# A change to a kernel

A Trainium2 kernel in Tile. Each change is traced through the code before it is run; then its result is given, and at the end why.

## The inputs

From the reference program:

~~~python
D_MODEL = 2048
BATCH = 1
SEQ = 256
DEPTH = 1
POOL_WIDTH = D_MODEL // 2
POOL_WINDOWS = (2, 4, 8, 16)
POOL_GROUPS = len(POOL_WINDOWS)
POOL_GROUP_DIM = POOL_WIDTH // POOL_GROUPS
SB_HEAD_DIM = 128
SB_HEADS = (D_MODEL // 2) // SB_HEAD_DIM
SB_WIDTH = SB_HEADS * SB_HEAD_DIM
N_BRANCHES = 2
IN_WIDTH = POOL_WIDTH + 3 * SB_WIDTH + N_BRANCHES * D_MODEL
D_FF = 4 * D_MODEL
Q_BLOCK = 128
N_MOD = 6
EPS = 1e-6
ATTN_WIDTH = D_MODEL // 2
ATTN_HEAD_DIM = 128
ATTN_HEADS = ATTN_WIDTH // ATTN_HEAD_DIM
DILATED_BRANCHES = ((128, 1), (512, 4), (2048, 16))
ROPE_THETA = 500000.0
ROPE_DIM = ATTN_HEAD_DIM // 4
HG_WIDTH = D_MODEL - ATTN_WIDTH
HG_EXPAND = 128
HG_HEADS = HG_WIDTH // HG_EXPAND
HG_CHUNK = 64
MIX_WIDTH = ATTN_WIDTH + HG_WIDTH
IN_COLS = 3 * ATTN_WIDTH + 4 * HG_WIDTH
D_FF_2 = 4 * D_MODEL
_drawn_inputs = setup_inputs
def setup_inputs(seed=0):
    out = dict(first_inputs(seed))
    for name, value in second_inputs(seed + 1).items():
        if name != "x":
            out[name + "_2"] = value
    return out
def setup_inputs(seed=0):
    import zlib
    import numpy as np
    out = dict(_drawn_inputs(seed))
    spreads = {}
    factors = {'norm1_w': 5.295,
     'q_norm_w': 8.0,
     'k_norm_w': 8.0,
     'pool_scale': 3.775,
     'norm1_w_2': 4.807,
     'q_norm_w_2': 8.0,
     'k_norm_w_2': 8.0,
     'attn_out_norm_w_2': 36.458,
     'hg_lb_logits_2': 8.0,
     'hg_norm_w_2': 8.0,
     'norm2_w_2': 11.031,
     'norm2_w': 3.852}
    for name, (base, spread) in spreads.items():
        noise = np.random.default_rng([zlib.crc32(name.encode()), seed]).standard_normal(out[name].shape)
        drawn = base * np.exp(spread * noise) if base else spread * noise
        out[name] = __import__('jax').numpy.asarray(drawn.astype(out[name].dtype))
    for name, factor in factors.items():
        out[name] = (out[name] * factor).astype(out[name].dtype)
    return out
~~~

## The kernel

This version passes the check below. Parts that the changes do not touch are left out, as marked.

~~~python
import math
from contextlib import ExitStack
import numpy as np
import concourse.bass as bass
import concourse.tile as tile
from concourse import mybir
F32 = mybir.dt.float32
F32R = mybir.dt.float32r
BF16 = mybir.dt.bfloat16
I32 = mybir.dt.int32
U8 = mybir.dt.uint8
AF = mybir.ActivationFunctionType
ALU = mybir.AluOpType
AX = mybir.AxisListType
PSUM = bass.MemoryType.PSUM
P = 128
D = 2048
S = 256
KD = D // P
NH = 8
EPS = 1e-6
NEG = -1.0e30
WINDOWS = (2, 4, 8, 16)
TWO_PI = (6.28125, float(np.float32(127 * 2.0 ** -16)),
          float(np.float32(2 * math.pi - 6.28125 - 127 * 2.0 ** -16)))
RAWB = 4
HLB = 4
LOOK = 3
ADAB = 2
_PK = {}
# ... lines 31 to 37 left out
NPK = _n
class Seg:
    def __init__(self, lhs, ks, end=None, tag="acc", end_tt=None, tail=2):
        self.lhs, self.ks, self.end, self.tag, self.end_tt = lhs, list(ks), end, tag, end_tt
        self.tail = tail if end_tt else 0
        self.acc = None
        self.left = [len(self.ks)] * 2
def lag(n):
    for _ in range(n):
        yield
class Net:
    def __init__(self, ctx, tc, A):
        self.ctx, self.tc, self.nc, self.A = ctx, tc, tc.nc, A
        mk = lambda name, bufs, **kw: ctx.enter_context(tc.tile_pool(name=name, bufs=bufs, **kw))
        self.fix = mk("fix", 1)
        self.rawp = mk("rawp", RAWB)
# ... lines 54 to 56 left out
        self.t2p = mk("t2p", 4)
# ... lines 58 to 60 left out
        self.fix.tile([P, 96], F32, tag="pad0", name="pad")
# ... lines 62 to 73 left out
        self.raw = {}
# ... lines 75 to 77 left out
    def phase(self, **pools):
        self.scope.close()
        for name, bufs in pools.items():
            setattr(self, name, self.scope.enter_context(self.tc.tile_pool(name=name, bufs=bufs)))
    def pk(self, name, j=0, n=None):
        c, w = _PK[name]
        return self.pkt[:, c + j:c + j + (w if n is None else n)]
    def t2(self, shape=(P, 512), dt=F32, name="t2"):
        return self.t2p.tile(list(shape), dt, tag="t2", name=name)
    def ms(self, shape=(P, 512), dt=F32):
        return self.psp.tile(list(shape), dt, tag="ms", name="ms")
    def tables(self, which):
        if self.set_now != which:
            self.set_now = which
            self.nc.scalar.preload_act_table_set(
                {"exp": "natural_log_exp_and_others", "sig": "sigmoid_and_others", "silu": "silu_and_others"}[which])
    def at(self, sub, f):
        self.pre_pe.setdefault(sub, []).append(f)
    def spawn(self, gen):
        self.side.append(gen)
    def add_block(self, src, units):
        b = self.nblk
        self.nblk += 1
        self.queue.append(("w", b, src))
        self.subs.append((b, 0, units[:2]))
        self.subs.append((b, 1, units[2:]))
        return 2 * b
    def add_seg(self, srcs, seg):
        first = len(self.subs)
        for i, src in enumerate(srcs):
            self.add_block(src, [(seg, k) for k in seg.ks[4 * i:4 * i + 4]])
        return first
    def add_pair(self, srcs, a, b):
        first = len(self.subs)
        for i, src in enumerate(srcs):
            self.add_block(src, [(g, g.ks[2 * i + j]) for g in (a, b) for j in range(2)])
        return first
    def add_ada(self, item):
        self.queue.append(("a", item[1:], item[0]))
    def add_call(self, f):
        self.queue.append(("f", f, None))
    def pump(self):
        while self.q_dma < len(self.queue):
            kind, what, src = self.queue[self.q_dma]
            if kind == "w":
                if what - self.prepped // 2 >= RAWB:
                    return
                t = self.rawp.tile([P, 4, 512], F32, tag="raw", name="raw")
                self.nc.sync.dma_start(out=t, in_=src)
                self.raw[what] = t
            elif kind == "a":
                if len(self.ada_dma) - self.ada_done >= ADAB:
                    return
                t = self.adap.tile([P, D], F32, tag="ada", name="ada")
                self.nc.sync.dma_start(out=t, in_=src)
                self.ada_dma.append(t)
            self.q_dma += 1
    def ada_product(self, j, mod, cb):
        t = self.ada_dma[self.ada_done]
        self.nc.vector.tensor_tensor_reduce(
            out=t, in0=t, in1=cb(), scale=1.0, scalar=0.0, op0=ALU.mult, op1=ALU.add,
            accum_out=mod[:, j:j + 1])
        self.ada_dma[self.ada_done] = None
        self.ada_done += 1
    def prep_hi(self):
        b, half, _ = self.subs[self.split]
        if half == 0:
            while True:
                kind, what, _ = self.queue[self.q_use]
                self.q_use += 1
# ... lines 148 to 150 left out
                if kind == "a":
                    self.ada_product(*what)
                    self.pump()
                else:
                    what()
        raw = self.raw[b]
        hi = self.hlp.tile([P, 2, 512], F32R, tag="hi", name="hi")
        src = raw[:, 2 * half:2 * half + 2, :]
        self.nc.scalar.copy(hi, src)
        self.hl[self.split] = hi, src
        self.split += 1
    def prep_lo(self):
        hi, src = self.hl[self.prepped]
        lo = self.hlp.tile([P, 2, 512], F32R, tag="lo", name="lo")
        self.nc.vector.tensor_tensor(out=lo, in0=src, in1=hi.bitcast(F32), op=ALU.subtract)
        self.hl[self.prepped] = (hi, lo)
        b, half, _ = self.subs[self.prepped]
        self.prepped += 1
        if half:
            del self.raw[b]
        self.pump()
    def prep_to(self, n):
        while self.prepped < min(n, len(self.subs)):
            if self.split == self.prepped:
                self.prep_hi()
            self.prep_lo()
    def interleave(self, plan):
        where = {}
        for first, step, items in plan:
            for i, it in enumerate(items):
                where.setdefault(first + int(i * step), []).append(it)
        q = self.queue
        self.queue = []
        for e in q:
            if e[0] == "w":
                for it in where.pop(e[1], ()):
                    (self.add_call if callable(it) else self.add_ada)(it)
            self.queue.append(e)
        assert not where
    def step(self):
        for g in list(self.side):
            try:
                next(g)
            except StopIteration:
                self.side.remove(g)
    def run(self):
        self.pump()
        s, n = 0, len(self.subs)
        while s < n:
            seg, norm, m = self.subs[s][2][0][0], self.fresh.get(s), 1
            t, nxt = seg.tail, None
            if norm:
                m = 4
            elif t and seg.left[0] == 2 * t and all(u[0] is seg for i in range(t) for u in self.subs[s + i][2]):
# ... lines 205 to 208 left out
            if m == 1:
                self.step()
            if norm:
                self.prep_to(s + 3)
                norm.stats(1)
            self.prep_to(s + 1 + LOOK)
            todo = []
# ... lines 216 to 218 left out
            if m == 1:
                self.unit(*todo[0][0])
                self.step()
                self.unit(*todo[0][1])
            else:
                for tt in range(2):
                    for i in range(m):
                        self.step()
                        if norm:
                            norm.between(tt, i)
                        if nxt and (tt, i) == (1, 3):
                            nxt.head(0)
                            self.prep_hi()
                            self.pre_end.append(self.prep_hi)
                        for u in todo[i]:
                            self.unit(*u, (tt,))
                        if tt and (norm or nxt and i < 2):
                            self.prep_to(s + m + 1 + i)
            s += m
        while self.side:
            self.step()
    def unit(self, seg, k, hi, lo, tts=(0, 1)):
        if seg.acc is None:
            seg.acc = [self.psp.tile([P, 512], F32, tag=seg.tag, name="acc") for _ in range(2)]
        for tt in tts:
# ... lines 244 to 247 left out
            a = seg.acc[tt]
            self.nc.tensor.matmul(a, xh, hi, start=first, stop=False)
            self.nc.tensor.matmul(a, xh, lo, start=False, stop=False)
            self.nc.tensor.matmul(a, xl, hi, start=False, stop=last)
            if last and seg.end_tt:
                while self.pre_end:
# ... lines 254 to 257 left out
    def act_tiles(self):
        tiles = {}
        def get(i):
            if i not in tiles:
                tiles[i] = self.actp.tile([P, 4, 2, S], F32R, tag="act", name="act")
            return tiles[i]
        return get, self.lhs_of(get)
    def lhs_of(self, get):
        return lambda k, part, tt: get(k // 4)[:, k % 4, part, tt * P:(tt + 1) * P]
    def rstd(self, ss, n, d, out=None):
        nc = self.nc
        w = self.fix.tile([P, 4, n], F32, tag=f"rstd{n}", name="rstd", bufs=2)
        v, r, q, u = (w[:, i, :] for i in range(4))
        self.tables("exp")
        nc.scalar.activation(u, ss, AF.Ln, scale=1.0 / d, bias=self.eps)
        nc.vector.tensor_scalar(out=v, in0=ss, scalar1=1.0 / d, scalar2=EPS, op0=ALU.mult, op1=ALU.add)
        nc.scalar.activation(r, u, AF.Exp, scale=-0.5)
        nc.vector.scalar_tensor_tensor(out=q, in0=r, scalar=-0.5, in1=r, op0=ALU.mult, op1=ALU.mult)
        nc.vector.tensor_tensor(out=q, in0=q, in1=v, op=ALU.mult)
        out = r if out is None else out
        nc.vector.scalar_tensor_tensor(out=out, in0=q, scalar=1.5, in1=r, op0=ALU.add, op1=ALU.mult)
        return out
    def split_to(self, src, dst):
        nc = self.nc
        ps = self.ms([P, 4, P])
        for i in range(4):
            nc.tensor.transpose(ps[:, i, :], src[:, i * P:(i + 1) * P], self.ident)
        nc.scalar.copy(dst[:, :, 0, :], ps)
        nc.vector.tensor_tensor(out=dst[:, :, 1, :], in0=ps, in1=dst[:, :, 0, :].bitcast(F32), op=ALU.subtract)
    def gate_rows(self, col, dst):
        nc = self.nc
        yield from lag(3)
        ps = self.ms([16, P])
        nc.tensor.transpose(ps, col, self.ident)
        row = self.t2([16, P], name="grow")
        nc.scalar.copy(row, ps)
        gd = self.dramp.tile([16, P], F32, tag="gd", name="gd")
        nc.sync.dma_start(out=gd, in_=row)
        yield from lag(3)
        nc.sync.dma_start(out=dst, in_=gd.rearrange("a b -> (a b)").partition_broadcast(P))
    def mod_cols(self, mod, b, j0, name):
        t = self.fix.tile([P, 16], F32, tag="modc", name=name, bufs=4)
        self.nc.vector.tensor_tensor(out=t, in0=mod[:, j0:j0 + 16], in1=self.pk(b, j0, 16), op=ALU.add)
        return t
    def load_c2(self):
        assert self.ada_done == 96
        self.cb = self.fix.tile([P, D], F32, tag="cb", name="cb2")
        self.nc.sync.dma_start(out=self.cb, in_=self.A["c_2"].partition_broadcast(P))
    def silu_c2(self):
        self.tables("silu")
        self.nc.scalar.activation(self.cb, self.cb, AF.Silu)
    def modulate(self, src, dst, a, b):
        nc = self.nc
        h = self.t2([P, S], name="hm")
        nc.scalar.activation(dst[:, 0, :], src, AF.Identity, bias=b, scale=a)
        nc.vector.tensor_scalar(out=h, in0=src, scalar1=a, scalar2=b, op0=ALU.mult, op1=ALU.add)
        nc.vector.tensor_tensor(out=dst[:, 1, :], in0=h, in1=dst[:, 0, :].bitcast(F32), op=ALU.subtract)
    def residual(self, g, a, tt, gate, norm=None):
        nc = self.nc
        x = self.x[:, tt, g * 512:(g + 1) * 512]
        t = self.t2(name="res")
        if norm and g == 3:
            self.tables("exp")
        nc.vector.tensor_tensor(out=t, in0=a, in1=gate[:, g * 512:(g + 1) * 512], op=ALU.mult)
        nc.vector.tensor_tensor(out=x, in0=x, in1=t, op=ALU.add)
        if norm:
            nc.scalar.activation(t, x, AF.Square, accum_out=norm.ss[:, tt, g:g + 1])
            if g == 3 and tt == 0:
                norm.stats(0)
    def ffn(self, w1p, w1, w2, norm, mod, b, ada_base, next_norm=None, out=None):
        nc = self.nc
        first = len(self.subs)
        norm.attach(first)
        st = {}
        def pools():
            self.phase(fp=4, ffp=1)
        self.at(first, pools)
        def ff1_end(ft, g):
            def end(acc):
                f = ft[g] = self.fp.tile([P, 4, 2, S], F32R, tag="f", name="f")
                rs = []
                for tt in range(2):
                    r = self.t2(name="relu")
                    nc.scalar.activation(r, acc[tt], AF.Relu)
                    nc.scalar.activation(r, r, AF.Square)
                    rs.append(r)
                def go():
                    yield from lag(2)
                    for tt in range(2):
                        self.split_to(rs[tt], f[:, :, :, tt * P:(tt + 1) * P])
                self.spawn(go())
            return end
        def make_gate():
            assert self.ada_done >= ada_base + 96
            st["gate"] = self.ffp.tile([P, D], F32, tag="gate", name="gate2")
            col = self.mod_cols(mod, b, 80, "gate2c")
            yield
            yield from self.gate_rows(col, st["gate"])
        def early(g, c):
            def end(acc):
                if "sum" not in st:
                    st["sum"] = self.ffp.tile([P, 2, D], F32, tag="sum", name="fsum")
                cs = slice(g * 512, (g + 1) * 512)
                for tt in range(2):
                    d = st["sum"][:, tt, cs]
                    if c == 0:
                        nc.scalar.copy(d, acc[tt])
                    else:
                        nc.vector.tensor_tensor(out=d, in0=acc[tt], in1=d, op=ALU.add)
                if c == 2:
                    def go():
                        for tt in range(2):
                            yield from lag(2)
                            d, x = st["sum"][:, tt, cs], self.x[:, tt, cs]
                            nc.vector.tensor_tensor(out=d, in0=d, in1=st["gate"][:, cs], op=ALU.mult)
                            nc.vector.tensor_tensor(out=x, in0=x, in1=d, op=ALU.add)
                    self.spawn(go())
            return end
        def late(g):
            def end_tt(a, tt):
                self.residual(g, a, tt, st["gate"], next_norm)
                if out is not None:
                    cs = slice(g * 512, (g + 1) * 512)
                    nc.sync.dma_start(out=out[tt, :, cs], in_=self.x[:, tt, cs])
            return end_tt
        for c in range(4):
            ft = {}
            segs = [Seg(norm.lhs, range(16), ff1_end(ft, g)) for g in range(4)]
            if c == 0:
                self.add_pair([w1p[i] for i in range(8)], *segs[:2])
            else:
                for g in range(2):
                    self.add_seg([w1[4 * c + g, i] for i in range(4)], segs[g])
            for g in (2, 3):
                self.add_seg([w1[4 * c + g, i] for i in range(4)], segs[g])
            if c == 2:
                self.at(len(self.subs) - 24, lambda: self.spawn(make_gate()))
            f_lhs = self.lhs_of(lambda i, ft=ft: ft[i])
            for g in range(4):
                seg = Seg(f_lhs, range(16), early(g, c)) if c < 3 else Seg(f_lhs, range(16), end_tt=late(g), tail=4 if next_norm and g == 3 else 2)
                self.add_seg([w2[c, g, i] for i in range(4)], seg)
    def setup(self):
        nc, fix, A = self.nc, self.fix, self.A
        row = self.mixp.tile([1, 2 * D], F32, tag="B", name="crow")
        nc.sync.dma_start(out=row[:, 0:D], in_=A["c"].unsqueeze(0))
        nc.vector.memset(row[:, D:D + P], 1.0)
        self.cb = fix.tile([P, D], F32, tag="cb", name="cb")
# ... lines 405 to 408 left out
        for i in range(4):
            ps = self.ms()
            nc.tensor.matmul(ps, row[:, D:D + P], row[:, i * 512:(i + 1) * 512], start=True, stop=True)
            self.cbps.append(ps)
        self.x = fix.tile([P, 2, D], F32, tag="x", name="x0")
        for tt in range(2):
            nc.sync.dma_start(out=self.x[:, tt, :], in_=A["x"][tt])
        self.pkt = fix.tile([P, NPK], F32, tag="pk", name="pkt")
        fix.tile([P, 72], F32, tag="pad1", name="pad")
        self.cst = fix.tile([P, 2, P], F32, tag="cst", name="cst")
        nc.sync.dma_start(out=self.cst, in_=A["cst"])
        nc.sync.dma_start(out=self.pkt, in_=A["pk"])
        self.mask = self.t2([P, P], name="mask")
        nc.sync.dma_start(out=self.mask, in_=A["mask"])
        self.ident, self.tri = (self.cst[:, i, :] for i in range(2))
        one = fix.tile([P, 1], F32, tag="one", name="one")
        nc.vector.memset(one, 1.0)
        self.ones = one.to_broadcast([P, P])
        self.eps = fix.tile([P, 1], F32, tag="eps", name="eps")
        nc.vector.memset(self.eps, EPS)
        self.mod1 = fix.tile([P, 96], F32, tag="mod1", name="mod1")
        self.mod2 = fix.tile([P, 96], F32, tag="mod2", name="mod2")
    def setup2(self):
        nc, fix = self.nc, self.fix
        self.mb16 = fix.tile([P, 2, P], BF16, tag="mb16", name="mb16")
        nc.vector.tensor_copy(self.mb16[:, 0, :], self.mask)
        nc.vector.tensor_copy(self.mb16[:, 1, :], self.ident)
        self.wq = fix.tile([P, 4], F32, tag="wq", name="wq")
        sc = 1.0 / math.sqrt(128.0)
        for i, (n, f) in enumerate((("q_norm_w", sc), ("k_norm_w", 1.0), ("q_norm_w_2", sc), ("k_norm_w_2", 1.0))):
            nc.vector.tensor_scalar(out=self.wq[:, i:i + 1], in0=self.pk(n), scalar1=f, scalar2=None, op0=ALU.mult)
    def block1(self):
        nc, A = self.nc, self.A
        mp = self.mixp
        mod = self.mod1
        cb1 = lambda: self.cb
        ada = [(A["ada1"][j], j, mod, cb1) for j in range(96)]
        get, h_lhs = self.act_tiles()
        wb = self.fix.tile([P, 16], F32, tag="sA", name="wb", bufs=2)
        st = {}
        x = self.x
        tot = self.fix.tile([P, 2], F32, tag="sstot", name="sstot", bufs=2)
        junk = mp.tile([P, D], F32, tag="u", name="junk")
        for tt in range(2):
# ... lines 453 to 460 left out
        xT = mp.tile([P, KD, S], F32, tag="B", name="xT")
        for tt in range(2):
            for c in range(4):
                ps = self.ms([P, 4, P])
                for i in range(4):
                    nc.tensor.transpose(ps[:, i, :], x[:, tt, (4 * c + i) * P:(4 * c + i + 1) * P], self.ident)
                nc.scalar.copy(xT[:, 4 * c:4 * c + 4, tt * P:(tt + 1) * P], ps)
        self.at(6, self.setup2)
        def h_tile(k):
            sAB = self.fix.tile([P, 2], F32, tag="sAB", name="sAB", bufs=2)
            nc.vector.tensor_scalar(out=sAB[:, 0:1], in0=mod[:, 16 + k:17 + k], scalar1=self.pk("norm1_w", k, 1),
                                    scalar2=wb[:, k:k + 1], op0=ALU.mult, op1=ALU.add)
            nc.vector.tensor_tensor(out=sAB[:, 1:2], in0=mod[:, k:k + 1], in1=self.pk("b_ada", k, 1), op=ALU.add)
            self.modulate(xT[:, k, :], get(k // 4)[:, k % 4, :, :], sAB[:, 0:1], sAB[:, 1:2])
        def need(k):
            self.add_ada(ada[k])
            self.add_ada(ada[16 + k])
            self.add_call(lambda: h_tile(k))
        u = mp.tile([P, 2, 1024], F32, tag="u", name="u")
        v = mp.tile([P, 2, 1024], F32, tag="v", name="v")
        qkT, m, pT, oT = [], {}, {}, {}
        place = {}
        def part(key):
            n, g = key
            if n in "uv":
                return (u if n == "u" else v)[:, :, g * 512:(g + 1) * 512]
            if n == "ga":
                if key not in place:
                    place[key] = mp.tile([P, 2, 512], F32, tag=f"po{g - 2}", name="gap")
                return place[key]
            if "qk" not in place:
                place["qk"] = self.fix.tile([P, 4, 2, 512], F32, tag="x", name="qk")
            return place["qk"][:, 2 * "qk".index(n) + g]
        def mt():
            if "t" not in m:
                m["t"] = mp.tile([P, 2, D], F32, tag="B", name="m")
            return m["t"]
        def gate_a(g, acc):
            self.tables("sig")
            for tt in range(2):
                nc.scalar.activation(mt()[:, tt, g * 512:(g + 1) * 512], acc[tt], AF.Sigmoid)
        def part_end(key, c):
            def end(acc):
                d = part(key)
                for tt in range(2):
                    if c == 0:
                        nc.scalar.copy(d[:, tt, :], acc[tt])
                    else:
                        nc.vector.tensor_tensor(out=d[:, tt, :], in0=acc[tt], in1=d[:, tt, :], op=ALU.add)
# ... lines 510 to 513 left out
                elif key[0] in "qk":
                    if not qkT:
                        qkT.extend(mp.tile([P, NH, S], F32, tag=f"po{i}", name="qkT") for i in range(2))
# ... lines 517 to 524 left out
        held = {("ga", g): Seg(h_lhs, range(16), lambda acc, g=g: gate_a(g, acc), "ms") for g in range(2)}
# ... lines 526 to 551 left out
        def ya_end(g):
            def end(acc):
                for tt in range(2):
                    mm = m["t"][:, tt, g * 512:(g + 1) * 512]
                    nc.vector.tensor_tensor(out=mm, in0=acc[tt], in1=mm, op=ALU.mult)
            return end
# ... lines 558 to 561 left out
        def gb_end(g):
            def end(acc):
                self.tables("sig")
                sgb[g] = []
                for tt in range(2):
                    sg = self.t2(name="sg")
                    nc.scalar.activation(sg, acc[tt], AF.Sigmoid)
                    sgb[g].append(sg)
            return end
        def yb_end(g):
            def end(acc):
                for tt in range(2):
                    mm = m["t"][:, tt, g * 512:(g + 1) * 512]
                    t = sgb[g][tt]
                    nc.vector.tensor_tensor(out=t, in0=acc[tt], in1=t, op=ALU.mult)
                    nc.vector.tensor_tensor(out=mm, in0=mm, in1=t, op=ALU.add)
            return end
        def m_chunk(c):
            d = mget(c)
            for tt in range(2):
                self.split_to(m["t"][:, tt, c * 512:(c + 1) * 512], d[:, :, :, tt * P:(tt + 1) * P])
# ... lines 583 to 595 left out
        def x_again():
            self.x = self.fix.tile([P, 2, D], F32, tag="x", name="x1")
            for tt in range(2):
                nc.sync.dma_start(out=self.x[:, tt, :], in_=A["x"][tt])
        def make_gate():
            assert self.ada_done >= 48
            gate["t"] = mp.tile([P, D], F32, tag="v", name="gate1")
            col = self.mod_cols(mod, "b_ada", 32, "gate1c")
            yield
            yield from self.gate_rows(col, gate["t"])
        self.at(s_wo - 8, x_again)
        self.at(s_wo + 6, lambda: self.spawn(make_gate()))
        norm = Norm(self, "norm2_w", mod, "b_ada", 48, 64)
# ... lines 609 to 614 left out
    def reg(self, w, b0, seg):
        return self.add_seg([w[b0 + i] for i in range(4)], seg)
    def qk_rms(self, q, dst, wcol, rope=None, wait=6):
        nc = self.nc
        ss = self.fix.tile([P, 2, 4], F32, tag="qss", name="qss", bufs=3)
        j = self.t2(name="qj")
        for tt in range(2):
# ... lines 622 to 626 left out
        for tt in range(2):
# ... lines 628 to 630 left out
            if rope:
# ... lines 632 to 639 left out
                tm(out=x, in0=y[:, 0], in1=y[:, 1], op=ALU.add)
        yield from lag(wait)
        for tt in range(2):
            ps = self.ms([P, 4, P])
# ... lines 644 to 647 left out
    def pool_loads(self, i):
        if i == 0:
            self.bw = self.mixp.tile([P, 4, 384], F32, tag="band", name="bw")
            self.nc.sync.dma_start(out=self.bw, in_=self.A["bands"])
            self.wp = {}
        self.wp[i] = self.mixp.tile([P, 2, 2, S], F32, tag="wp", name="wp")
        self.nc.sync.dma_start(out=self.wp[i], in_=self.A["wpool"][i])
    def pool(self, u, pT):
        its = [self.pool_group(g, u, pT) for g in range(4)]
        for pr in (its[:2], its[2:]):
            while pr:
                for it in list(pr):
                    try:
                        next(it)
                    except StopIteration:
                        pr.remove(it)
                yield
        self.pool_done = True
    def pool_group(self, g, u, pT):
# ... lines 667 to 688 left out
        if "t" not in pT:
            pT["t"] = self.fix.tile([P, NH, 2, S], F32R, tag="x", name="pT")
# ... lines 691 to 697 left out
    def sb_attention(self, qkT, v, oT):
        nc, mp = self.nc, self.mixp
        while not getattr(self, "pool_done", False):
            yield
        o32 = mp.tile([P, NH, S], F32, tag="u", name="o32")
        yield from self.heads(range(NH), 7, lambda h: self.sb_head(h, qkT, v, o32))
        for i in range(2):
            oT[i] = mp.tile([P, 4, 2, S], F32R, tag=f"po{i}", name="oT")
            src = o32[:, 4 * i:4 * i + 4, :]
            nc.scalar.copy(oT[i][:, :, 0, :], src)
            nc.vector.tensor_tensor(out=oT[i][:, :, 1, :], in0=src, in1=oT[i][:, :, 0, :].bitcast(F32), op=ALU.subtract)
            yield
    def heads(self, hs, every, make):
        hs, its, tick = list(hs), [], 0
# ... lines 712 to 722 left out
    def sb_head(self, h, qkT, v, o32):
# ... lines 724 to 731 left out
        w = mp.tile([P, 2, 384], F32, tag="band" if h % 2 else "wp", name="sbw")
# ... lines 733 to 755 left out
    def block2_consts(self, mt):
        nc, fix, A = self.nc, self.fix2, self.A
        fix.tile([P, 88], F32, tag="pad", name="pad")
        raw = mt([P, 1536], "A1", "consts")
# ... lines 760 to 764 left out
        pos = fix.tile([P, 2], I32, tag="pos", name="pos")
# ... lines 766 to 770 left out
        self.lb = fix.tile([P, 2, NH], F32, tag="lb", name="lb")
# ... lines 772 to 786 left out
        self.lvl = fix.tile([P, 7, 64], U8, tag="lvl", name="lvl")
        self.cnt = fix.tile([P, 384], U8, tag="cnt", name="cnt")
        for dst, t in zip((self.lvl, self.cnt), masks):
            nc.vector.tensor_copy(dst, t)
        yield
        self.off = fix.tile([P, 384], BF16, tag="off", name="off")
# ... lines 793 to 797 left out
        for tt in range(2):
# ... lines 799 to 804 left out
        src = ang
# ... lines 806 to 817 left out
        self.rope = fix.tile([P, 2, 2, 2, 32], F32, tag="rope", name="rope")
# ... lines 819 to 830 left out
    def block2(self, norm, next_norm):
        nc, A = self.nc, self.A
        mod = self.mod2
        mx = {}
        mt = lambda shape, tag, name, dt=F32: self.mixp.tile(shape, dt, tag=tag, name=name)
# ... lines 836 to 838 left out
        def spill():
            self.xd = self.dramp.tile([2, P, D], F32, tag="xd", name="xd")
            for tt in range(2):
                nc.sync.dma_start(out=self.xd[tt], in_=self.x[:, tt, :])
        norm.after = spill
# ... lines 844 to 864 left out
                def go():
                    lf = mt([P, 4, S], f"P{i}", "lf")
                    key = mt([P, 4, S], f"k{i}", "key")
                    hg[i]["P"], hg[i]["k"] = lf, key
                    def use(tt, ps):
                        for j in range(4):
                            h = 4 * i + j
                            nc.vector.tensor_scalar(out=lf[:, j, tt * P:(tt + 1) * P], in0=ps[:, j, :],
                                                    scalar1=self.lb[:, 1, h:h + 1], scalar2=self.lb[:, 0, h:h + 1],
                                                    op0=ALU.mult, op1=ALU.add)
                    yield from to_F(acc, AF.Sigmoid, use)
                    yield
                    self.tables("exp")
                    nc.vector.tensor_scalar(out=key, in0=lf, scalar1=-1.0, scalar2=1.0, op0=ALU.mult, op1=ALU.add)
                    for j in range(2):
                        lj = lf[:, 2 * j:2 * j + 2, :].rearrange("p a b -> p (a b)")
                        t = self.t2(name="flow")
                        nc.vector.tensor_scalar(out=t, in0=lj, scalar1=2.0 ** 64, scalar2=1.0, op0=ALU.mult, op1=ALU.min)
                        nc.vector.tensor_scalar(out=t, in0=t, scalar1=2.0 ** -64, scalar2=None, op0=ALU.max)
                        nc.vector.tensor_scalar(out=lj, in0=lj, scalar1=2.0 ** -64, scalar2=None, op0=ALU.max)
                        nc.scalar.activation(t, t, AF.Ln)
                        nc.scalar.activation(lj, lj, AF.Ln)
                        nc.vector.tensor_tensor(out=lj, in0=lj, in1=t, op=ALU.add)
# ... lines 888 to 892 left out
            def end(acc):
                def go():
                    q = mt([P, 4, S], f"q{i}", "qf")
                    hg[i]["q"] = q
                    def use(tt, ps):
                        nc.scalar.activation(q[:, :, tt * P:(tt + 1) * P], ps, AF.Copy, scale=128.0 ** -0.5)
                    yield from to_F(acc, AF.Silu, use)
                it = go()
                next(it)
                self.spawn(it)
                if i == 0:
                    self.spawn(self.hg_build(hg, mt))
# ... lines 905 to 908 left out
        def av_end(g):
            def end(acc):
                if g == 0:
                    mx["v"] = mt([P, 2, 1024], "av", "av")
                for tt in range(2):
                    nc.scalar.copy(mx["v"][:, tt, g * 512:(g + 1) * 512], acc[tt])
            return end
        def qk_end(i, g):
            def end(acc):
                if "t" not in mx:
                    mx["t"] = self.fix.tile([P, 2, NH, S], F32, tag="x", name="qkT2")
                q = []
                for tt in range(2):
                    t = self.t2(name="qs")
                    nc.scalar.copy(t, acc[tt])
                    q.append(t)
                self.spawn(self.qk_rms(q, mx["t"][:, i, 4 * g:4 * g + 4, :], self.wq[:, 2 + i:3 + i],
                                       lambda tt: self.rope[:, i, tt, :, :], 6))
                if i == 1:
                    self.spawn(self.dl_attention(mx, g, mt))
# ... lines 929 to 933 left out
        def gi_end(g):
            def end(acc):
                t = mx["gi", g] = mt([P, 2, 512], ("q1", "k1")[g], "gi")
                for tt in range(2):
                    nc.scalar.copy(t[:, tt, :], acc[tt])
            return end
        def gg_end(g):
            def end(acc):
                t = mx["gg", g] = mt([P, 2, 512], ("S", "kt")[g], "gg")
                self.tables("silu")
                for tt in range(2):
                    nc.scalar.activation(t[:, tt, :], acc[tt], AF.Silu)
                self.spawn(self.hg_out(g, hg, mx))
            return end
# ... lines 948 to 954 left out
        def m_lhs(k, part, tt):
            t = mx["m0"][k // 2][:, k % 2] if k < 4 else mget(k // 4)[:, k % 4]
            return t[:, part, tt * P:(tt + 1) * P]
# ... lines 958 to 963 left out
        def x_again():
            self.x = self.fix.tile([P, 2, D], F32, tag="x", name="x2")
            for tt in range(2):
                nc.sync.dma_start(out=self.x[:, tt, :], in_=self.xd[tt])
        def make_gate():
            assert self.ada_done >= 96 + 48
            gate["t"] = mt([P, D], "av", "gate1")
            col = self.mod_cols(mod, "b_ada_2", 32, "gate1c")
            yield
            yield from self.gate_rows(col, gate["t"])
# ... lines 974 to 978 left out
    def hg_build(self, hg, mt):
        nc = self.nc
        for i in range(2):
            yield from lag(6 if i == 0 else 0)
            Pf, key, qf = hg[i]["P"], hg[i]["k"], hg[i]["q"]
            A = hg[i]["A"] = mt([P, 4, 384], f"A{i}", "A")
# ... lines 985 to 1029 left out
    def hg_out(self, g, hg, mx):
        nc = self.nc
        A, gi, gg = hg[g]["A"], mx["gi", g], mx["gg", g]
        if g == 0:
            yield
        ss = self.fix.tile([P, 2, 4], F32, tag="qss", name="oss", bufs=3)
# ... lines 1036 to 1062 left out
    def hg_mix(self, g, mx, mget):
        nc = self.nc
        d = mget(2 + g)
        wc = self.pk("hg_norm_w_2")
        for tt in range(2):
            ps = self.ms([P, 4, P])
            for i in range(4):
                nc.tensor.transpose(ps[:, i, :], mx["gg", g][:, tt, i * P:(i + 1) * P], self.ident)
            ts = slice(tt * P, (tt + 1) * P)
            nc.scalar.activation(d[:, :, 0, ts], ps, AF.Identity, scale=wc)
            nc.vector.scalar_tensor_tensor(out=d[:, :, 1, ts], in0=ps, scalar=wc, in1=d[:, :, 0, ts].bitcast(F32),
                                           op0=ALU.mult, op1=ALU.subtract)
    def attn_out(self, mx, g, dst):
        nc = self.nc
        a = mx["a", g]
        for i in range(2):
            ps = self.ms([P, 2, S])
            for j in range(2):
                for tt in range(2):
                    nc.tensor.transpose(ps[:, j, tt * P:(tt + 1) * P], a[:, tt, (2 * i + j) * P:(2 * i + j + 1) * P],
                                        self.ident)
            for j in range(2):
                k = 4 * g + 2 * i + j
                wc = self.pk("attn_out_norm_w_2", k, 1)
                dd = dst(k)
                nc.scalar.activation(dd[:, 0, :], ps[:, j, :], AF.Identity, scale=wc)
                nc.vector.scalar_tensor_tensor(out=dd[:, 1, :], in0=ps[:, j, :], scalar=wc, in1=dd[:, 0, :].bitcast(F32),
                                               op0=ALU.mult, op1=ALU.subtract)
    def dl_attention(self, mx, g, mt):
        nc = self.nc
        yield from lag(9)
        if g == 0:
            mx["ass"] = self.fix.tile([P, 2, NH], F32, tag="ass", name="ass")
        else:
            while not mx.get("half"):
                yield
        mx["a", g] = mt([P, 2, 512], ("k0", "P1")[g], "aT")
        yield from self.heads(range(4 * g, 4 * g + 4), 6, lambda h: self.dl_head(h, mx, mt))
        mx["half"] = True
        if g == 1:
            tot = self.fix.tile([P, 2], F32, tag="sstot", name="astot", bufs=2)
            nc.vector.tensor_reduce(out=tot, in_=mx["ass"], axis=AX.X, op=ALU.add)
            r = self.rstd(tot, 2, 1024)
            for c in range(2):
                for tt in range(2):
                    a = mx["a", c][:, tt, :]
                    nc.vector.tensor_scalar(out=a, in0=a, scalar1=r[:, tt:tt + 1], scalar2=None, op0=ALU.mult)
            yield from lag(3)
            mx["m0"] = [mt([P, 2, 2, S], t, "m0", F32R) for t in ("P0", "q0")]
            self.attn_out(mx, 0, lambda k: mx["m0"][k // 2][:, k % 2])
    def dl_head(self, h, mx, mt):
        nc = self.nc
        q, k = mx["t"][:, 0, h, :], mx["t"][:, 1, h, :]
        mm = lambda *a, **kw: nc.tensor.matmul(*a, skip_group_check=True, **kw)
        z = self.ms([P, 384])
        mm(z[:, 0:P], q[:, 0:P], k[:, 0:P], start=True, stop=False)
        mm(z[:, P:], q[:, P:], k, start=False, stop=True)
        w = mt([P, 2, 384], ("P0", "q0")[h % 2], "dlw")
        p, pT = w[:, 0, :], w[:, 1, :]
        st = self.fix.tile([P, 3, 2], F32, tag="dls", name="dls", bufs=2)
        yield
        parts = (slice(0, P), slice(P, 384))
        for t, c in enumerate(parts):
            nc.vector.tensor_tensor_reduce(out=p[:, c], in0=z[:, c], in1=self.off[:, c], scale=1.0, scalar=NEG,
# ... lines 1127 to 1134 left out
        nc.vector.reciprocal(st[:, 2, :], st[:, 1, :])
        yield from lag(4)
        ps = self.ms([P, 3, P])
        for i in range(3):
            nc.tensor.transpose(ps[:, i, :], p[:, i * P:(i + 1) * P], self.ident)
        nc.scalar.copy(pT, ps.rearrange("p a b -> p (a b)"))
        yield from lag(2)
        o = self.ms([P, 2, P])
        v = [mx["v"][:, t, h * P:(h + 1) * P] for t in range(2)]
        mm(o[:, 0, :], pT[:, 0:P], v[0], start=True, stop=False)
        mm(o[:, 1, :], pT[:, P:2 * P], v[0], start=False, stop=False)
        mm(o[:, 1, :], pT[:, 2 * P:], v[1], start=False, stop=True)
        yield
        a = mx["a", h // 4]
# ... lines 1149 to 1152 left out
class Norm:
    def __init__(self, net, w_name, mod, b, j_shift, j_scale, ada=0):
        self.n, self.w_name, self.mod, self.b, self.j, self.ada = net, w_name, mod, b, (j_shift, j_scale), ada
        self.ss = net.fix.tile([P, 2, 4], F32, tag="ss", name="ss", bufs=2)
        self.r = net.fix.tile([P, 2], F32, tag="nr", name="nr", bufs=2)
        self.get, self.lhs = net.act_tiles()
        self.xn = {}
        self.after = None
    def attach(self, sub):
        n = self.n
        n.at(sub - 6, self.columns)
        n.fresh[sub] = self
        for i in range(4, 8):
            if i % 2 == 0:
                n.at(sub + 2 * i - 4, lambda i=i: self.chunk(i // 2))
            n.at(sub + 2 * i - 2, lambda i=i: self.pair(i))
    def between(self, tt, i):
        if (tt, i) == (0, 3):
            self.head(1)
            self.chunk(1)
        elif tt and i in (1, 2):
            self.pair(1 + i)
    def columns(self):
        n, (js, jc) = self.n, self.j
        assert n.ada_done >= self.ada + max(js, jc) + 16
        self.B = n.mod_cols(self.mod, self.b, js, "shiftc")
        sc = n.mod_cols(self.mod, self.b, jc, "scalec")
        self.A = n.fix.tile([P, 16], F32, tag="sA", name="sA", bufs=2)
        n.nc.vector.scalar_tensor_tensor(out=self.A, in0=sc, scalar=1.0, in1=n.pk(self.w_name), op0=ALU.add,
                                         op1=ALU.mult)
    def stats(self, tt):
        n = self.n
        tot = n.fix.tile([P, 2], F32, tag="sstot", name="sstot", bufs=2)[:, 0:1]
        n.nc.vector.tensor_reduce(out=tot, in_=self.ss[:, tt, :], axis=AX.X, op=ALU.add)
        r = self.r[:, tt:tt + 1]
        n.rstd(tot, 1, D, out=r)
        xn = self.xn[0, tt] = n.t2(name="xn")
        n.nc.vector.tensor_scalar(out=xn, in0=n.x[:, tt, 0:512], scalar1=r, scalar2=None, op0=ALU.mult)
    def chunk(self, c):
        n = self.n
        for tt in range(2):
            xn = self.xn[c, tt] = n.t2(name="xn")
            n.nc.scalar.activation(xn, n.x[:, tt, c * 512:(c + 1) * 512], AF.Copy, scale=self.r[:, tt:tt + 1])
    def head(self, tt):
        n = self.n
        nc = n.nc
        ps = n.ms([P, 4, P])
        for k in range(4):
            nc.tensor.transpose(ps[:, k, :], self.xn[0, tt][:, k * P:(k + 1) * P], n.ident)
        h = n.t2([P, 4, P], name="hm4")
        d = self.get(0)[:, :, :, tt * P:(tt + 1) * P]
        for j in range(2):
            for k in (2 * j, 2 * j + 1):
                nc.scalar.activation(h[:, k, :], ps[:, k, :], AF.Identity, bias=self.B[:, k:k + 1], scale=self.A[:, k:k + 1])
            ks = slice(2 * j, 2 * j + 2)
            nc.scalar.copy(d[:, ks, 0, :], h[:, ks, :])
        for j in range(2):
            ks = slice(2 * j, 2 * j + 2)
            nc.vector.tensor_tensor(out=d[:, ks, 1, :], in0=h[:, ks, :], in1=d[:, ks, 0, :].bitcast(F32), op=ALU.subtract)
    def pair(self, i):
        n = self.n
        nc, c = n.nc, i // 2
        ps = n.ms([P, 2, S])
        for j in range(2):
            o = ((2 * i + j) % 4) * P
            for tt in range(2):
                nc.tensor.transpose(ps[:, j, tt * P:(tt + 1) * P], self.xn[c, tt][:, o:o + P], n.ident)
        for j in range(2):
            k = 2 * i + j
            n.modulate(ps[:, j, :], self.get(k // 4)[:, k % 4, :, :], self.A[:, k:k + 1], self.B[:, k:k + 1])
        if i == 7 and self.after:
            self.after()
def net(tc, A, out):
    with ExitStack() as ctx:
        n = Net(ctx, tc, A)
        with tc.manual_schedule():
            n.phase(mixp=1)
            n.setup()
            norm = n.block1()
            norm2 = Norm(n, "norm1_w_2", n.mod2, "b_ada_2", 0, 16, 96)
            n.ffn(A["ff1p_1"], A["ff1_1"], A["ff2_1"], norm, n.mod1, "b_ada", 0, next_norm=norm2)
            norm3 = Norm(n, "norm2_w_2", n.mod2, "b_ada_2", 48, 64, 96)
            n.block2(norm2, norm3)
            n.ffn(A["ff1p_2"], A["ff1_2"], A["ff2_2"], norm3, n.mod2, "b_ada_2", 96, out=out)
            ada2 = [(A["ada2"][j], j, n.mod2, lambda: n.cb) for j in range(96)]
            r = n.ada_rest
            n.interleave([(37, 2, r[:4]), (45, 1.05, r[4:34]), (77, 3, r[34:36]), (83, 1, r[36:48]),
                          (100, 1.6, r[48:]), (127, 1, [n.load_c2]), (129, 1, [n.silu_c2]),
                          (130, 1.6, ada2[:58]), (230, 2.6, ada2[58:80]), (302, 2.5, ada2[80:])])
            n.run()
            n.scope.close()
STARTUP = 48
CHUNKS = (0, 4, 10, 16)
def startup_blocks():
    keys = [("ga", 0), ("ga", 1), ("ga", 2), ("ga", 3), ("q", 0), ("k", 0), ("q", 1), ("k", 1),
            ("u", 0), ("u", 1), ("v", 0), ("v", 1)]
    out = []
    ch = CHUNKS
    for c in range(len(ch) - 1):
        ks = range(ch[c], ch[c + 1])
        if c < len(ch) - 2:
            out += [(g, k) for k in ks for g in keys[:4]]
            rest = keys[4:]
        else:
            rest = [keys[i] for i in (2, 3, 4, 0, 5, 1, 6, 8, 7, 9, 10, 11)]
        out += [(g, k) for g in rest for k in ks]
    return [out[i:i + 4] for i in range(0, len(out), 4)]
def pack(inp):
# ... lines 1261 to 1264 left out
    for name in _PK:
        a = f(name)
        if name == "hg_lb_logits_2":
            pk.append(np.concatenate([col(a[0]), col(a[1])], 1))
        else:
            pk.append(col(a[0]))
    dev["pk"] = np.concatenate(pk, 1)
# ... lines 1272 to 1286 left out
    def groups(w):
        k, n = w.shape
        return w.reshape(k // 512, 4, P, n // 512, 512).transpose(3, 0, 2, 1, 4)
    def pair(w, a, b):
        k = w.shape[0]
        two = np.stack([w[:, a * 512:(a + 1) * 512], w[:, b * 512:(b + 1) * 512]], 1)
        return two.reshape(k // 256, 2, P, 2, 512).transpose(0, 2, 3, 1, 4).reshape(k // 256, P, 4, 512)
# ... lines 1294 to 1300 left out
    base = {"u": 0, "q": 1024, "k": 2048, "v": 3072, "ga": 4096, "gb": 6144}
    cols = lambda key: slice(base[key[0]] + 512 * key[1], base[key[0]] + 512 * key[1] + 512)
    first = np.stack([np.stack([w[k * P:(k + 1) * P, cols(key)] for key, k in bl], 1) for bl in startup_blocks()])
    dev["win1"] = np.concatenate([first, groups(w[:, 6144:]).reshape(16, P, 4, 512)])
# ... lines 1305 to 1316 left out
    dev["inv"] = np.tile(inv, (P, 1))
# ... lines 1318 to 1326 left out
_ORDER = ["x", "c", "c_2", "pk", "cst", "mask", "bands", "positions", "inv", "rope_w", "cnt", "lvl",
          "ada1", "win1", "wpool", "wa", "wb", "wop", "wo", "ff1p_1", "ff1_1", "ff2_1",
          "ada2", "win2", "woutp", "wout", "ff1p_2", "ff1_2", "ff2_2"]
def kernel(**inputs):
    import concourse.bacc as bacc
    from concourse.bass_utils import run_bass_kernel_spmd
    dev = pack(inputs)
    nc = bacc.Bacc("TRN2", target_bir_lowering=False, num_devices=1)
    arrays, aps = {}, {}
    for name in _ORDER:
        a = dev[name]
        arrays[f"in_{name}"] = a
        aps[name] = nc.dram_tensor(f"in_{name}", a.shape, mybir.dt.from_np(a.dtype), kind="ExternalInput").ap()
    out = nc.dram_tensor("out", (2, P, D), F32, kind="ExternalOutput").ap()
# ... lines 1341 to 1345 left out
~~~

## The check

Each version is built for the chip and then run in the instruction-level simulator with its race detector on. The run must end, and the outputs must be finite and agree with the reference within bounds. A version can fail by a data race, a semaphore race, a deadlock, NaN or inf, wrong values, a read of memory that it has not written, or a refusal by the build. The simulator fills memory that was never written with NaN and refuses most reads of bytes that still belong to an earlier tile. Tile gives a tile its slot at its first write; tiles of one tag take their slots in the order in which the code first writes them, while other ready work may be reordered; a deadlock over slots is found when the kernel is built. The race detector takes semaphore waits and drains, with what follows from them, as order. Queue order serves between TensorE's matmuls and transposes, except in the row-tile case below; on another engine it does not order a compute instruction's write after an earlier compute instruction's read, whatever the distance. It also counts as data races, when nothing orders them, two engines on one PSUM bank and 32-partition quadrant, reads included; two matmuls from different row tiles of one tiling mode into one bank and quadrant; and two Pool instructions in which different Q7 cores both read or both write the same 16 partitions, the cores being counted from each operand's start partition. A wait on an engine's compute instruction covers its earlier compute instructions. Most reads of SBUF or PSUM bytes last written under another tensor's name are refused, padding included.

## Change 1, to the kernel above

~~~diff
--- before.py
+++ after.py
@@ -284,6 +284,17 @@
             nc.tensor.transpose(ps[:, i, :], src[:, i * P:(i + 1) * P], self.ident)
         nc.scalar.copy(dst[:, :, 0, :], ps)
         nc.vector.tensor_tensor(out=dst[:, :, 1, :], in0=ps, in1=dst[:, :, 0, :].bitcast(F32), op=ALU.subtract)
+    def split_blocks(self, src, dst):
+        nc = self.nc
+        t = self.t2([P, 4, P], name="rT")
+        s4 = src.rearrange("p (g q f) -> p g q f", g=4, q=4)
+        for a in range(4):
+            ts = slice(32 * a, 32 * a + 32)
+            for q in range(4):
+                nc.vector.transpose(t[32 * q:32 * q + 32, :, ts], s4[ts, :, q, :])
+            yield
+        nc.scalar.copy(dst[:, :, 0, :], t)
+        nc.vector.tensor_tensor(out=dst[:, :, 1, :], in0=t, in1=dst[:, :, 0, :].bitcast(F32), op=ALU.subtract)
     def gate_rows(self, col, dst):
         nc = self.nc
         yield from lag(3)
@@ -324,7 +335,7 @@
             nc.scalar.activation(t, x, AF.Square, accum_out=norm.ss[:, tt, g:g + 1])
             if g == 3 and tt == 0:
                 norm.stats(0)
-    def ffn(self, w1p, w1, w2, norm, mod, b, ada_base, next_norm=None, out=None):
+    def ffn(self, w1p, w1, w2, norm, mod, b, ada_base, next_norm=None, out=None, blocks=False):
         nc = self.nc
         first = len(self.subs)
         norm.attach(first)
@@ -344,7 +355,11 @@
                 def go():
                     yield from lag(2)
                     for tt in range(2):
-                        self.split_to(rs[tt], f[:, :, :, tt * P:(tt + 1) * P])
+                        d = f[:, :, :, tt * P:(tt + 1) * P]
+                        if blocks:
+                            yield from self.split_blocks(rs[tt], d)
+                        else:
+                            self.split_to(rs[tt], d)
                 self.spawn(go())
             return end
         def make_gate():
@@ -1233,7 +1248,7 @@
             n.ffn(A["ff1p_1"], A["ff1_1"], A["ff2_1"], norm, n.mod1, "b_ada", 0, next_norm=norm2)
             norm3 = Norm(n, "norm2_w_2", n.mod2, "b_ada_2", 48, 64, 96)
             n.block2(norm2, norm3)
-            n.ffn(A["ff1p_2"], A["ff1_2"], A["ff2_2"], norm3, n.mod2, "b_ada_2", 96, out=out)
+            n.ffn(A["ff1p_2"], A["ff1_2"], A["ff2_2"], norm3, n.mod2, "b_ada_2", 96, out=out, blocks=True)
             ada2 = [(A["ada2"][j], j, n.mod2, lambda: n.cb) for j in range(96)]
             r = n.ada_rest
             n.interleave([(37, 2, r[:4]), (45, 1.05, r[4:34]), (77, 3, r[34:36]), (83, 1, r[36:48]),
~~~

### Trace

1. The diff, hunk by hunk.
   - Hunk 1 adds `split_blocks(src, dst)`. It takes one tile `rT`, [128, 4, 128] F32 (2048 bytes per partition), from pool `t2p`, tag `t2`. It issues 16 `nc.vector.transpose` calls with a `yield` after every four, then one ScalarE copy and one VectorE subtract into `dst`. No PSUM is used.
   - Hunk 2 adds the parameter `blocks=False` to `ffn`.
   - Hunk 3 changes `go()` in `ff1_end`: with `blocks`, each `tt` runs `yield from self.split_blocks(rs[tt], d)` instead of `split_to`.
   - Hunk 4 passes `blocks=True` to the second `ffn` only.

2. Indices of the transposes. `s4` splits column 128g + 32q + f. For a and q, the input is `s4[32a:32a+32, :, q, :]`, shape [32, 4, 32], and the output is `t[32q:32q+32, :, 32a:32a+32]`, also [32, 4, 32]. Transposing each 32×32 block in place gives t[32q+f, g, 32a+p] = src[32a+p, 128g+32q+f].
   - First trip a=0, q=0: tokens 0-31, features 0-31 of each g.
   - Middle trip a=2, q=1: tokens 64-95 land in columns 64-95 of partitions 32-63.
   - Last trip a=3, q=3: partitions 96-127, columns 96-127.
   - All 16 pairs cover the whole of t. The old code gave ps[p, i, token] = src[token, 128i+p], which is the same map, so the values agree.

3. Is the transpose legal? The Trainium skill's Vector engine page says the DVE transposes 32×32 blocks independently, SBUF to SBUF. Each call has one SBUF input and starts at a quadrant boundary, so no instruction with two inputs in different quadrants arises. The subtract has `t` and `dst`, both from partition 0. Whether the builder accepts this 3-D form is not visible in the code; nothing printed speaks against it.

4. Is `f` complete before FF2 reads it? `go()` now needs 11 steps: steps 1 and 2 are lag, steps 3 to 6 hold the four groups of tt 0, step 7 finishes tt 0 and starts tt 1, steps 8 to 10 hold the rest, and step 11 finishes. In the m == 1 path `run` calls `self.step()` before each unit. The last FF1 segment ends after its last unit, so FF2 unit j has j+1 steps before it. `ft[3]` is first read by k = 12, preceded by 13 steps. For `late`, with tail 2, units 12 to 15 go in the m path, which also steps before its first unit. 13 ≥ 11, so the writes are in the code before the reads.

5. Slots of `t2`. The pool is `self.t2p = mk("t2p", 4)`, and `self.t2p.tile(list(shape), dt, tag="t2", name=name)` puts everything under one tag: four slots. `ff1_end` writes two tiles, `r = self.t2(name="relu")` for tt 0 and 1, and holds them in `rs` until `go()` reads them. Formerly `split_to` took only PSUM, so one FF1 group held two slots. Now it needs `rT` while its own source is still being read. The question is whether four slots suffice when two groups overlap.

6. A lone FF1 segment. For g = 2, 3, or any c ≥ 1, an `add_seg` segment spans 8 subs, or 16 steps, against 11 for `go()`. At step 3 the live tiles are rs[0], rs[1] and rT0, three of four. At step 7 the code finishes rT0 and starts rT1; at most four are live. So a lone segment fits when no other t2 user overlaps.

7. The paired segments at c = 0. `self.add_pair([w1p[i] for i in range(8)], *segs[:2])` makes blocks with units `for g in (a, b) for j in range(2)`. `add_block` splits them as `units[:2]` and `units[2:]`. The last block, i = 7, therefore has (a,14),(a,15) in half 0, sub first+14, and (b,14),(b,15) in half 1, sub first+15. Segment a has both of its last units in sub first+14, and segment b in first+15.

8. Walking it, in the m == 1 path (the norm path covers the first four subs only, and FF1 segments have no `end_tt`, so `tail` is 0). Part of `unit` is left out; the end is taken at the segment's last unit, as `ff1_end` receives the finished accumulators.
   - Sub first+14: unit (a,14), unit (a,15). `end` of a writes A0 and A1 and spawns go_a.
   - Sub first+15: `self.step()` puts go_a at lag 1; unit (b,14); `self.step()` puts go_a at lag 2; unit (b,15). `end` of b writes B0 and B1 and spawns go_b.
   - Sub first+16: `self.step()` resumes go_a a third time. It enters `split_blocks(rs[0], d)` and issues the first transpose into rT of a.
   
   At that point the t2 tiles first written and not finished are A0, A1, B0, B1. That is four, which equals the bufs.

9. Can any of the four be released before rT's first write?
   - A0 is read by `s4[ts, :, q, :]` in all 16 transposes, and these are the instructions that write rT.
   - A1 is read only by the tt 1 transposes, in go_a steps 7 to 10.
   - B0 and B1 are read only by go_b, which resumes for its third time one sub later, and only through a further rT tile of the same tag.
   
   Every release therefore waits for an instruction that needs a slot, or that comes behind one that does. rT of a waits for A0's release, and A0's release waits for the transpose into rT of a: a closed cycle.

10. Could reordering help? Tiles of one tag are first written in code order, so A0, A1, B0, B1 precede rT. The Relu writes of B0 and B1 cannot be postponed behind rT. Could earlier Norm tiles make room? Chunks 2 and 3 are at first+4 and first+8, and the pairs at first+6 to first+12, so they are done; they only add pressure. In the old version go_a's third step read A0 and A1 into PSUM with no new t2 tile, which is why four slots sufficed.

11. Remaining places. The `f` tiles (`fp=4`) are first written after the previous c's FF2 has been traced, so they have slots. The first `ffn` keeps `split_to`. `grow` and `res` use t2 later, after the point in step 8.

12. Weighing. The indices and the readiness of `f` hold. The slot cycle at sub first+16 of the second FFN is independent of timing, since the four relu tiles are all held when the fifth t2 tile wants its first write. It is found when the kernel is built. The lesser risk is that the builder refuses the 3-D transpose form beforehand. The forecast is a deadlock over the `t2` slots.

Verdict before the run: it deadlocks (chance of passing: 4 in 100).

### Result

The version deadlocked.

~~~text
DeadlockException: Deadlock detected!
Tile rT_14025 (needed by I-14026, InstStreamTranspose from kernel.py::294) is waiting for a slot of tag 't2' of pool 't2p' (bufs=4); all of that tag's slots are held by relu_13996, relu_13999, relu_14019, relu_14022.
Tile raw_14034 (needed by I-14035, InstDMACopy from kernel.py::126) is waiting for a slot of tag 'raw' (without tag= or offset=, a tile's tag is its name) of pool 'rawp' (bufs=4); all of that tag's slots are held by raw_13846, raw_13895, raw_13944, raw_13979.
If the tiles on a line above must be live at the same time, raise bufs= for their tag or give some of them another tag.
  line 1356, in kernel: with tile.TileContext(nc) as tc:
~~~

## Trying a fix

Steps 8 and 9 found this fault: relu_13996 and relu_13999 are A0 and A1, relu_14019 and relu_14022 are B0 and B1, and rT_14025 is the fifth tile for bufs=4. The raw_14034 line is likely a consequence of the stalled work.

~~~diff
--- before.py
+++ after.py
@@ -287,13 +287,13 @@
     def split_blocks(self, src, dst):
         nc = self.nc
-        t = self.t2([P, 4, P], name="rT")
         s4 = src.rearrange("p (g q f) -> p g q f", g=4, q=4)
         for a in range(4):
             ts = slice(32 * a, 32 * a + 32)
+            t = self.ffp.tile([P, 4, 32], F32, tag="rT", name="rT", bufs=2)
             for q in range(4):
-                nc.vector.transpose(t[32 * q:32 * q + 32, :, ts], s4[ts, :, q, :])
+                nc.vector.transpose(t[32 * q:32 * q + 32, :, :], s4[ts, :, q, :])
+            nc.scalar.copy(dst[:, :, 0, ts], t)
+            nc.vector.tensor_tensor(out=dst[:, :, 1, ts], in0=t, in1=dst[:, :, 0, ts].bitcast(F32), op=ALU.subtract)
             yield
-        nc.scalar.copy(dst[:, :, 0, :], t)
-        nc.vector.tensor_tensor(out=dst[:, :, 1, :], in0=t, in1=dst[:, :, 0, :].bitcast(F32), op=ALU.subtract)
     def gate_rows(self, col, dst):
         nc = self.nc
~~~

Each `rT` now has its own tag and is written and consumed between two yields, so no generator holds it while another asks. The relu tiles need no further `t2` slot to be freed. Space grows by 2 x 512 bytes: 58368 per partition for `fp` and `ffp`, below the 59392 of block 1's printed `mixp` tags. The last `f` write moves to step 10, before 13. Left over is the risk that the simulator treats the 3-D transpose otherwise than step 2 assumes. Chance of passing: 80 in 100.

The patched version passed the check.

The run confirms the forecast for the simulator, and the open risk did not come true: the 3-D transpose into SBUF gives values within bounds. The patched version was not run on a chip. The patch cures the fault and adds no order by hand. It gives up the single copy and subtract per `tt`: there are now four of each. The first FFN keeps `split_to`, so no other printed place needs mending.

## Why change 1 failed

The deciding rule, from the check's terms, is that a tile takes its slot at its first write, in code order within its tag. When every slot of a tag is held by a tile whose release waits, directly or through other instructions, for the first write of a further tile of that tag, the further tile can never be placed.

Before the change `split_to` wrote its transposes to a PSUM tile of tag `ms`. Two overlapping groups then needed exactly the four `t2` slots.

On a chip. The build stops while the instructions are being ordered, so no program exists and nothing reaches a chip.

The trace in hindsight. The forecast of a deadlock was right, for the printed cause. Steps 8 and 9 decided it.

Step 9 is false in two phrases: "A1 is read only by the tt 1 transposes" and "B0 and B1 are read only by go_b". `nc.scalar.activation(r, r, AF.Square)` also reads every relu tile, in place. The last readers, which govern the release, are as stated, so the cycle stands.

Step 8 took the end call in `unit` from partly left-out lines; the four relu tiles that the message lists agree with it. Step 3's doubt about the 3-D transpose is settled for the check: the patched version passes with the same inputs and the same [32, 4, 32] output shape in SBUF, though its output rows are contiguous there.

To carry over. When a change adds a scratch tile under a tag that also holds its source, count the live tiles of that tag where two producers finish closest together, here the `add_pair` segments, against `bufs`.
